# A change to a kernel

A Trainium2 kernel in raw Bass. Each change is traced through the code before it is run; then its result is given, and at the end why.

## The inputs

From the reference program:

~~~python
D_MODEL = 1024
BATCH = 1
SEQ = 512
DEPTH = 2
DEC_BATCH = 8
DEC_SEQ = 4
PAST_LEN = 1024
PAGE_SIZE = 128
N_BRANCH = 4
D_BR = D_MODEL // N_BRANCH
HEAD_DIM = 64
N_HEADS = D_BR // HEAD_DIM
CONV_W = 3
POOL_WINDOWS = (2, 4, 8, 16)
POOL_GROUP = D_BR // len(POOL_WINDOWS)
POOL_CTX = max(POOL_WINDOWS) - 1
RANK_W = D_MODEL // 16
RANK_A = D_MODEL // 16
RANK_G = D_MODEL // 8
D_CONV_IN = 3 * D_BR
D_RWKV_IN = 3 * D_BR + RANK_W + RANK_A + RANK_G
D_POOL_IN = D_BR
D_SB_IN = 3 * D_BR
D_IN = D_CONV_IN + D_RWKV_IN + D_POOL_IN + D_SB_IN
IN_SPLITS = (D_CONV_IN, D_CONV_IN + D_RWKV_IN, D_CONV_IN + D_RWKV_IN + D_POOL_IN)
RWKV_SPLITS = (D_BR, 2 * D_BR, 3 * D_BR, 3 * D_BR + RANK_W, 3 * D_BR + RANK_W + RANK_A)
D_FF = ((8 * D_MODEL // 3 + 127) // 128) * 128
N_MOD = 9
SB_BLOCK = 128
SB_BIAS_INIT = -8.0
EPS = 1e-6
LNX_EPS = 64e-5
kernel_name = 'hybrid_conv_rwkv7_pool_stickbreak_step'
~~~

The reference program's inputs, by name, type and shape:

~~~text
x_prompt: float32 [1, 512, 1024]
x_sample: float32 [8, 4, 1024]
c_prompt: float32 [1, 1024]
c_sample: float32 [8, 1024]
cache_k: float32 [2, 80, 128, 4, 64]
cache_v: float32 [2, 80, 128, 4, 64]
page_table: int32 [8, 8]
state_conv: float32 [2, 8, 2, 256]
state_shift: float32 [2, 8, 1024]
state_wkv: float32 [2, 8, 4, 64, 64]
state_pool: float32 [2, 8, 15, 256]
ada_w: float32 [2, 1024, 9216]
ada_b: float32 [2, 9216]
norm_g: float32 [2, 3, 1024]
w_ffn_up: float32 [2, 2, 1024, 5632]
w_ffn_down: float32 [2, 2, 2816, 1024]
w_in: float32 [2, 1024, 2816]
conv_w: float32 [2, 3, 256]
rwkv_mu: float32 [2, 1024]
rwkv_w0: float32 [2, 256]
rwkv_w2: float32 [2, 64, 256]
rwkv_a0: float32 [2, 256]
rwkv_a2: float32 [2, 64, 256]
rwkv_g2: float32 [2, 128, 256]
rwkv_k_k: float32 [2, 256]
rwkv_k_a: float32 [2, 256]
rwkv_r_k: float32 [2, 256]
rwkv_lnx_g: float32 [2, 256]
rwkv_lnx_b: float32 [2, 256]
pool_w: float32 [2, 4, 64, 64]
pool_scale: float32 [2, 256]
q_norm_g: float32 [2, 64]
k_norm_g: float32 [2, 64]
sb_bias: float32 [2, 4]
w_gate: float32 [2, 4, 1024, 1024]
w_branch: float32 [2, 4, 256, 1024]
w_out: float32 [2, 1024, 1024]
~~~

## The kernel

This version passes the check below. Parts that the changes do not touch are left out, as marked.

~~~python
from contextlib import ExitStack
import numpy as np
import concourse.bass as bass
from concourse import mybir
F32 = mybir.dt.float32
I32 = mybir.dt.int32
ALU = mybir.AluOpType
ACT = mybir.ActivationFunctionType
P = 128
D_MODEL, DEPTH = 1024, 2
KT = D_MODEL // P
TP, NSEQ, TD = 512, 8, 4
TS = NSEQ * TD
T = TP + TS
HALF = T // 2
NTT = TP // P
D_BR, HD, NH = 256, 64, 4
FF = 2816
FT = FF // P
DOWN_K = FT // 2
# ... lines 21 to 23 left out
CH = 64
# ... lines 25 to 33 left out
IDENT, ONES, BIAS = 0, P, 2 * P
MASKS = BIAS + 4
(BLK, TRI, CAUS, CNEG) = [MASKS + P * i for i in range(4)]
(M16U, M16L, E32L, E64L, SU64, LE64, ID64) = [MASKS + 4 * P + CH * i for i in range(7)]
# ... lines 38 to 44 left out
NCST = SEQM + NSEQ
# ... lines 46 to 50 left out
    for at, m in ((IDENT, i == j), (ONES, i >= 0), (BLK, same(HD)), (TRI, i >= j), (CAUS, i < j)):
        c[:, at:at + P] = m
    for at, m in ((M16U, same(16) & (i < j)), (M16L, same(16) & (i > j)),
                  (E32L, same(32) & ~same(16) & (i > j)), (E64L, same(64) & ~same(32) & (i > j)),
                  (SU64, i < j), (LE64, i <= j), (ID64, i == j)):
# ... lines 56 to 63 left out
    earlier = (seq[:, None] == k // TD) & (k % TD < q[:, None])
# ... lines 65 to 108 left out
    before = [(a, b, c) for a in range(DEPTH) for b in range(2) for c in range(1, PAIRS + 1)
              if (a, b, c) < (l, f, r) and chunk_of(a, b, c) is not None]
# ... lines 111 to 114 left out
    before = [1 for a in range(DEPTH) for b in range(3) if (a, b) < (l, n) and norm_chunk(a, b) is not None]
# ... lines 116 to 126 left out
    per, base = len(POOL_STEPS) + 4, f * POOL_PAIRS
# ... lines 128 to 137 left out
SEVEN_CHUNKS = (DOWN_CHUNKS, ((0, 4),), DOWN_CHUNKS)
# ... lines 139 to 170 left out
    def __init__(self, sem, per_layer, credit=0, unit=1):
        self.sem, self.per_layer, self.credit, self.unit = sem, per_layer, credit, unit
    def upto(self, layer, n):
        return layer * (self.per_layer * self.unit) + (n * self.unit + self.credit)
def build(nc, xT, cT, cst_d, lp_d, pages_d, w_ada, w_up, w_down, w_in, w_gate, w_branch, w_out,
          cache_d, o_y, o_k, o_v, o_conv, o_shift, o_wkv, o_pool):
    ctx = ExitStack()
    with ctx:
# ... lines 179 to 188 left out
        cst = sb("cst", [P, NCST])
# ... lines 190 to 202 left out
        def carve(at, *shape):
            n = int(np.prod(shape))
            v = ws[:, at:at + n]
            if len(shape) == 2:
                v = v.rearrange("p (a b) -> p a b", a=shape[0])
            if len(shape) == 3:
                v = v.rearrange("p (a b c) -> p a b c", a=shape[0], b=shape[1])
            if len(shape) == 4:
                v = v.rearrange("p (a b c d) -> p a b c d", a=shape[0], b=shape[1], c=shape[2])
            return v, at + n
        CR = 4 * 1024
        cache, at = carve(0, 4, 4, 256)
# ... lines 215 to 247 left out
        at = CR
        Bt, at = carve(at, 2, P)
        ARt, _ = carve(at, 2, 2, P)
        At, at = carve(at, 2, P)
        Rt, at = carve(at, 2, P)
        Kt_, at = carve(at, 2, P)
        Bp, at = carve(at, 2, P)
        Kp, at = carve(at, 2, P)
        mat0 = at
        MA, at = carve(at, 4, CH)
        MB, at = carve(at, 4, CH)
        MC, at = carve(at, 4, CH)
        MD, at = carve(at, 4, CH)
# ... lines 261 to 266 stand in the diff
        xt2 = proj[:, 20:22, :]
        kkv, bv = proj[:, 8:10, :], proj[:, 10:12, :]
        gg, bon = proj[:, 12:14, :], proj[:, 14:16, :]
        e1, at = carve(0, 2, T)
        e3, at = carve(at, 2, T)
        e2, at = carve(at, 2, T)
        sig_d, at = carve(at, 2, HALF)
        prod_d, at = carve(at, HALF)
        assert at <= CR
        yb = y[:, 2:4, :]
        k_turned, q_turned = (masked_room[:, 1024 * i:1024 * i + 1024].rearrange("p (f n) -> p f n", f=2) for i in range(2))
        wb = masked_room[:, :]
        E64 = wb[:, 0:256].rearrange("p (h n) -> p h n", h=4)
        LakT = wb[:, 256:512].rearrange("p (h n) -> p h n", h=4)
        MrbT = wb[:, 512:768].rearrange("p (h n) -> p h n", h=4)
        MrkT = wb[:, 768:1024].rearrange("p (h n) -> p h n", h=4)
        xtf = xt2.rearrange("p f n -> p (f n)")
        turned, vt, r0 = xtf[:, 0:512], xtf[:, 512:768], xtf[:, 768:1024]
        bptok, kptok = xtf[:, 0:256], xtf[:, 256:512]
        rtail = sb("rtail", [P, 3 * 256 + 4 + 16])
        sat = rtail[:, 0:256]
        sbd = rtail[:, 256:512].rearrange("p (f n) -> p f n", f=2)
        stmp = rtail[:, 512:768].rearrange("p (f n) -> p f n", f=2)
# ... lines 290 to 322 left out
        ps = ctx.enter_context(nc.psum_tensor("ps", [P, 8, 512], F32))
# ... lines 324 to 357 left out
        def slot(h):
            return 2 * (h % 2) + h // 2
# ... lines 360 to 372 left out
        def settled(bank=None):
# ... lines 374 to 377 left out
        def col(at, n=1):
# ... lines 379 to 383 left out
        def across(v, n):
            return v.unsqueeze(1).to_broadcast([v.shape[0], n, v.shape[1]])
# ... lines 386 to 464 left out
        RW_PE, RW_DVE, RW_ACT = 10 + 2 * 3 + 1, 8 + 2 * 2 + 1, 6 + 2
# ... lines 466 to 468 left out
        rw_pe = signal("rwkv_tile_products", NTT * RW_PE)
        rw_dve = signal("rwkv_tile_vector", NTT * RW_DVE)
        rw_act = signal("rwkv_tile_scalar", NTT * RW_ACT)
# ... lines 472 to 487 left out
        def _(sp_):
# ... lines 489 to 491 left out
            sp_.dma_start(cst[:, 0:MASKS], cst_d[:, 0:MASKS]).then_inc(const_loaded.sem, 16)
# ... lines 493 to 544 left out
            for l in range(DEPTH):
                sp_.wait_ge(mix_done.sem, mix_done.upto(l, 0))
                sp_.wait_ge(wkv_stored.sem, wkv_stored.upto(l, 0))
                for stage, n, _ in STAGES[l]:
                    for i in range(n):
# ... lines 550 to 557 left out
                        if stage == "up0" and i == 18:
                            if l == 0:
                                sp_.dma_start(cst[:, MASKS:NCST], cst_d[:, MASKS:NCST]).then_inc(mask_loaded.sem, 16)
# ... lines 561 to 590 left out
        def _(pool):
            pool.dma_start(pages[:, :], pages_d).then_inc(pages_loaded.sem, 16)
            pool.wait_ge(pages_loaded.sem, 16)
            for l in range(DEPTH):
# ... lines 595 to 602 left out
                def block_sums(stage, place, unit, n):
                    slot, sums = panel_wait(pool, l, stage, place), wsum[unit % 2][:, :, 0:n]
# ... lines 605 to 625 left out
                def inner_sums(f, r, name, to, top, low):
                    nc.gpsimd.tensor_tensor(to[0], low[:, 0:2], low[:, 2:4], ALU.add).then_inc(pr_pool.sem, 1)
                    nc.gpsimd.tensor_tensor(to[2], top[:, 0:2], low[:, 0:2], ALU.subtract).then_inc(pr_pool.sem, 1)
# ... lines 629 to 724 left out
        def _(pe_):
            def mm(out, lhsT, rhs, start=True, stop=True, skip=False):
                return nc.tensor.matmul(out, lhsT, rhs, start=start, stop=stop, skip_group_check=skip)
            def cmat(at, n=P, rows=P):
                return cst[0:rows, at:at + n]
# ... lines 730 to 787 left out
            def ffn(l, f):
# ... lines 789 to 806 left out
                def pair(r):
# ... lines 808 to 814 left out
                    def tok(k0, n0):
# ... lines 816 to 906 left out
                for q in range(SINGLE):
# ... lines 908 to 913 left out
                    def tok(k0, n0):
# ... lines 915 to 951 left out
            def seven(l, d):
                f, chunks, half_rows = d // 2, SEVEN_CHUNKS[d], (DOWN_K, 4, DOWN_K)[d]
# ... lines 954 to 977 left out
                for p in range(4):
                    for c, (k0, n) in enumerate(chunks):
# ... lines 980 to 986 left out
                        def tok(half, n0):
# ... lines 988 to 1025 left out
            def last_gates(l, fill):
# ... lines 1027 to 1032 left out
                for p in range(4):
# ... lines 1034 to 1037 left out
                    def tok(k0, n0):
# ... lines 1039 to 1077 left out
            for l in range(DEPTH):
# ... lines 1079 to 1110 left out
                tile(0, cmat(BLK), 0, sqk, 3, 1).then_inc(qk_sum.sem, 1)
# ... lines 1112 to 1146 left out
                def scores(h):
                    ft, po = h // 2, HD * (h % 2)
                    own, other = slice(po, po + HD), slice(HD - po, P - po)
# ... lines 1150 to 1191 left out
                for h in range(NH):
                    po = HD * (h % 2)
                    pe_.wait_ge(at_dve.sem, at_dve.upto(l, 3 * h + 2))
                    def within(kt):
                        b, c0, w = SEG[kt]
                        mm(ps[:, b, c0:c0 + w], cmat(TRI), sp[:, OFF[kt]:OFF[kt] + w], start=True, stop=kt == NTT - 1,
                           skip=True)
# ... lines 1199 to 1231 left out
                nc.tensor.transpose(ps[0:TS, 0, 0:P], zn[:, :], cmat(IDENT)).then_inc(se_pe.sem, 1)
# ... lines 1233 to 1245 left out
                nc.tensor.transpose(ps[:, 7, 0:P], own1, cmat(IDENT)).then_inc(se_pe.sem, 1)
# ... lines 1247 to 1262 left out
                for ft in range(2):
                    low_rank(ft, slice(64, 128), ft)
                low_rank(3, slice(0, 64), 0).then_inc(rp_pe.sem, 1)
                fills(2, 3)
                pe_.wait_ge(rp_act.sem, rp_act.upto(l, 4))
                low_rank(3, slice(0, 64), 1)
# ... lines 1269 to 1271 left out
                fills(3, 4)
                pe_.wait_ge(rp_act.sem, rp_act.upto(l, 6))
                pe_.wait_ge(rp_dve.sem, rp_dve.upto(l, 2))
                for ft in range(2):
                    m = tile(ft, cmat(BLK), 0, bon, ft, 1)
                m.then_inc(rp_pe.sem, 1)
                fills(4, 5)
                pe_.wait_ge(rp_dve.sem, rp_dve.upto(l, 4))
                for ft in range(2):
# ... lines 1281 to 1306 stand in the diff
                            r, at = slice(HD * q, HD * q + HD), n * 2 * TS + ft * TS
                            m = mm(ps[0:TS, q, at:at + TS], lhsT[r, ft, 0:TS], rhs[r, ft, 0:TS])
                    return m
                def small_heads(b, lhsT, rhs):
                    for h in range(NH):
                        m = mm(ps[0:TS, b, h * TS:h * TS + TS], lhsT[0:TS, h, 0:TS], rhs[0:TS, h, 0:TS])
                    return m
                for tt in range(NTT):
                    def piece(k):
                        fill(8 * tt + 8 + k // 2, 5 * (k % 2), 5 * (k % 2) + 5)
                    def tile_dve(n):
                        return rw_dve.upto(l, n + tt * RW_DVE)
                    def tile_act(n):
# ... lines 1320 to 1402 stand in the diff
                pe_.wait_ge(rs_dve.sem, rs_dve.upto(l, 1))
                pe_.wait_ge(rw_dve.sem, rw_dve.upto(l, rw_dve.per_layer))
                small(0, Bt, At)
                small(1, At, Bt)
                small(2, Kt_, At)
                small(3, Bt, Rt)
                small(4, Kt_, Rt)
                for ft in range(2):
                    nc.tensor.transpose(ps[0:TS, 2, ft * P:ft * P + P], Bp[:, ft, 0:TS], cmat(IDENT))
                    nc.tensor.transpose(ps[0:TS, 2, 256 + ft * P:256 + ft * P + P], Kp[:, ft, 0:TS],
                                        cmat(IDENT))
                for ft in range(2):
                    m = nc.tensor.transpose(ps[0:TS, 3, ft * P:ft * P + P], v_[:, ft, TP:T], cmat(IDENT))
# ... lines 1416 to 1420 left out
                m = small_heads(0, MA, MB)
# ... lines 1422 to 1428 left out
                for h in range(NH):
                    ft, po = h // 2, HD * (h % 2)
# ... lines 1431 to 1449 left out
                for h in range(NH):
                    ft, po = h // 2, HD * (h % 2)
                    o, c2 = ps[po:po + HD, 7, 2 * TS + ft * TS:2 * TS + ft * TS + TS], slice(h * HD, h * HD + HD)
# ... lines 1453 to 1455 left out
                for q in range(2):
                    pe_.wait_ge(rs_dve.sem, rs_dve.upto(l, 5 + q))
                    for h in range(NH):
                        ft, po = h // 2, HD * (h % 2)
# ... lines 1460 to 1478 left out
        def _(act):
            own = [0]
            def link(layer, ins):
                own[0] += 1
                ins.then_inc(act_own.sem, 1)
                act.wait_ge(act_own.sem, act_own.upto(layer, own[0]))
            def f(out, in_, func, **kw):
                return nc.scalar.activation(out, in_, func, **kw)
            def log_and_exp_tables():
                nc.scalar.preload_act_table_set("natural_log_exp_and_others")
            def copy_modulation(l, chunk, done, number, bank=6):
                act.wait_ge(done.sem, done.upto(0, number))
                act.wait_ge(mod_pe.sem, mod_pe.upto(l, chunk))
                f(turned_mod, ps[:, bank, 0:256], ACT.Copy).then_inc(mod_act.sem, 1)
# ... lines 1493 to 1499 left out
            def seven(l, d):
                chunks = len(SEVEN_CHUNKS[d])
                if d < 2 or l + 1 < DEPTH:
                    log_and_exp_tables()
                for p in range(4):
                    act.wait_ge(wi_pe.sem, wi_pe.upto(l, 7 * unit_of(SEVEN[d], chunks * p + chunks - 1) + 1))
# ... lines 1506 to 1511 left out
                    f(first_out, ps[:, seven_bank(d, p, 0), 0:HALF], ACT.Copy).then_inc(dn_act.sem, 1)
# ... lines 1513 to 1537 left out
            def ffn(l, n):
                norm(l, 2 * n)
                def pair(r):
# ... lines 1541 to 1543 left out
                    for a in range(2):
# ... lines 1545 to 1547 left out
                        f(pair_first[:, HALF * a:HALF * a + HALF], ps[:, 3 * a, 0:HALF], ACT.Copy).then_inc(pr_act.sem, 1)
# ... lines 1549 to 1554 left out
                for q in range(SINGLE):
# ... lines 1556 to 1559 left out
                    f(first_out, ps[:, bx, 0:HALF], ACT.Copy).then_inc(wi_act.sem, 1)
# ... lines 1561 to 1572 left out
            for l in range(DEPTH):
# ... lines 1574 to 1594 left out
                f(vtok[0:TS, 4, :], ps[0:TS, 6, 0:256], ACT.Copy).then_inc(vt_act.sem, 1)
# ... lines 1596 to 1608 left out
                for h in range(NH):
# ... lines 1610 to 1615 left out
                    else:
                        act.wait_ge(at_pe.sem, at_pe.upto(l, 3 * NH))
                    po = HD * (h % 2)
                    f(y[po:po + HD, 6 + h // 2, 0:TP], ps[po:po + HD, 3, :], ACT.Copy).then_inc(at_act.sem, 1)
# ... lines 1620 to 1632 left out
                f(bk[:, 0:512], ps[:, 6, :], ACT.Copy).then_inc(se_act.sem, 1)
# ... lines 1634 to 1647 left out
                for ft in range(2):
                    m = f(halves(bv[:, ft, :]), pair(ft), ACT.Sigmoid, bias=col(A0 + ft))
                m.then_inc(rp_act.sem, 1)
                f(halves(e1[:, 0, :]), pair(3), ACT.Sigmoid, bias=col(W0)).then_inc(rp_act.sem, 1)
                gates(2, 3)
                act.wait_ge(rp_pe.sem, rp_pe.upto(l, 2))
                f(halves(e1[:, 1, :]), pair(3), ACT.Sigmoid, bias=col(W0 + 1)).then_inc(rp_act.sem, 1)
                for ft in range(2):
                    m = f(halves(gg[:, ft, :]), pair(ft), ACT.Copy)
                m.then_inc(rp_act.sem, 1)
                gates(3, 4)
                log_and_exp_tables()
                act.wait_ge(rp_dve.sem, rp_dve.upto(l, 3))
                link(l, f(xt2[:, :, :], xt2[:, :, :], ACT.Ln))
                f(xt2[:, :, :], xt2[:, :, :], ACT.Exp, scale=-0.5).then_inc(rp_act.sem, 1)
                act.wait_ge(rp_dve.sem, rp_dve.upto(l, 5))
                f(e2, e2, ACT.Exp)
                f(e1, e3, ACT.Exp)
                f(e3, e3, ACT.Exp, scale=-1.0).then_inc(rp_act.sem, 1)
                gates(4, 8)
# ... lines 1668 to 1698 stand in the diff
                f(turned[0:TS, :], ps[0:TS, 2, :], ACT.Copy)
                f(vt[0:TS, :], ps[0:TS, 3, 0:256], ACT.Copy).then_inc(rs_act.sem, 1)
                gates(40, 41)
                act.wait_ge(rs_pe.sem, rs_pe.upto(l, 3))
                f(r0[0:TS, :], ps[0:TS, 2, 0:256], ACT.Copy).then_inc(rs_act.sem, 1)
                gates(41, 42)
                act.wait_ge(rs_pe.sem, rs_pe.upto(l, 4))
                f(sat[0:TS, :], ps[0:TS, 1, 0:256], ACT.Copy).then_inc(rs_act.sem, 1)
                gates(42, 45)
# ... lines 1708 to 1710 left out
                for q in range(2):
                    rows = slice(HD * q, HD * q + HD)
                    act.dma_start(o_wkv[l, rows, :, 0, :], sbd[rows, :, rows])\
# ... lines 1714 to 1722 left out
                for p in range(4):
# ... lines 1724 to 1729 left out
                    f(first_out, ps[:, 0, 0:HALF], ACT.Copy).then_inc(gb_act.sem, 1)
# ... lines 1731 to 1734 left out
                    for k, to, got in ((3, gt[:, 1, HALF:T], third_out), (4, gt[:, 1, 0:HALF], fourth_out),
                                       (5, gt[:, 0, HALF:T], second_out)):
                        act.wait_ge(gb_dve.sem, gb_dve.upto(l, 5 * p + k))
                        f(to, got, ACT.Sigmoid).then_inc(gb_act.sem, 1)
# ... lines 1739 to 1742 left out
        def _(dve):
            V = nc.vector
            own = [0]
            def link(layer, ins):
                own[0] = own[0] + 1
                ins.then_inc(vec.sem, 1)
                dve.wait_ge(vec.sem, vec.upto(layer, own[0]))
            def tt_(out, a, b, op):
                return V.tensor_tensor(out, a, b, op)
# ... lines 1752 to 1779 left out
            def first_hidden_sums(l, n, a, b):
                dve.wait_ge(h_done.sem, h_done.upto(l, n * FT + DOWN_K + min(b, 4)))
                for j in range(a, b):
                    i, k = j // 4, j % 4
                    to, low = hid_sum(0, i, k), DOWN_K + k
# ... lines 1785 to 1811 left out
            def seven(l, d):
                gate, chunks = (16, 40, 64)[d], len(SEVEN_CHUNKS[d])
# ... lines 1814 to 1821 left out
                for p in range(4):
# ... lines 1823 to 1825 left out
                    def bank(j):
# ... lines 1827 to 1834 left out
                    tt_(second_out, first_out, bank(1), ADD).then_inc(dn_dve.sem, 1)
                    products(3)
                    tt_(third_out, first_out, bank(2), ADD).then_inc(dn_dve.sem, 1)
# ... lines 1838 to 1841 left out
                    tt_(fourth_out, third_out, bank(3), ADD).then_inc(dn_dve.sem, 1)
                    products(5)
                    drained(3)
                    tt_(second_out, fourth_out, bank(4), ADD).then_inc(dn_dve.sem, 1)
# ... lines 1846 to 1848 left out
                    tt_(third_out, third_out, bank(5), ADD).then_inc(dn_dve.sem, 1)
                    tt_(fourth_out, fourth_out, bank(5), ADD).then_inc(dn_dve.sem, 1)
# ... lines 1851 to 1854 left out
                    tt_(third_out, third_out, bank(6), ADD).then_inc(dn_dve.sem, 1)
# ... lines 1856 to 1858 left out
            def keep_modulation(l, chunk):
                dve.wait_ge(mod_pe.sem, mod_pe.upto(l, chunk + 1))
                got = ps[:, 7, 0:256].rearrange("p (c j n) -> p c j n", c=2, j=4)[:, :, :, 0:9]
                at = 8 * MOD_ORDER[chunk]
                to = mod[:, at:at + 8, :].rearrange("p (j c) n -> p c j n", c=2)
                bias = lp[:, ADAB + at:ADAB + at + 8].rearrange("p (j c) -> p c j", c=2)
                tt_(to, got, bias.unsqueeze(3).to_broadcast([P, 2, 4, 9]), ADD).then_inc(mod_done.sem, 1)
            def modulation_factors(l, chunks, norms, gates):
                dve.wait_ge(mod_done.sem, mod_done.upto(l, chunks))
# ... lines 1868 to 1877 left out
            def ffn(l, n):
# ... lines 1879 to 1887 left out
                def pair(r):
                    def blocks(v, a, b):
                        return v[:, QUARTER * a:QUARTER * b].rearrange("p (b n) -> p b n", n=QUARTER)
                    def got(bank, a, b):
                        return ps[:, bank, QUARTER * a:QUARTER * b]
                    def front(name, frm, to, main, other):
                        pair_pe(dve, l, n, r, name + ".1")
                        tt_(to[:, 0:QUARTER], frm[:, 0:QUARTER], got(main, 0, 1), ADD).then_inc(pr_dve.sem, 1)
                        pair_dve(dve, l, n, r, name + ".1")
                        tt_(to[:, 0:QUARTER], to[:, 0:QUARTER], got(main, 1, 2), ADD).then_inc(pr_dve.sem, 1)
                        pair_pe(dve, l, n, r, name + ".2")
                        tt_(blocks(to, 2, 4), blocks(frm, 2, 4), across(got(other, 0, 1), 2), ADD).then_inc(pr_dve.sem, 1)
# ... lines 1900 to 1902 left out
                        tt_(to[:, 3 * QUARTER:T], to[:, 3 * QUARTER:T], got(other, 1, 2), ADD).then_inc(pr_dve.sem, 1)
                    def rear(name, to, main):
                        pair_pe(dve, l, n, r, name + ".3")
                        pair_dve(dve, l, n, r, name + ".5")
                        tt_(blocks(to, 1, 4), blocks(to, 1, 4), across(got(main, 0, 1), 3), ADD).then_inc(pr_dve.sem, 1)
# ... lines 1908 to 1910 left out
                    def half(v, a):
                        return v[:, HALF * a:HALF * a + HALF]
# ... lines 1913 to 1935 left out
                    for a in range(2):
                        pair_pe(dve, l, n, r, ("M5a", "M5b")[a])
                        tt_(half(pair_c22, a), half(pair_third, a), ps[:, 2 + 3 * a, 0:HALF], ADD).then_inc(pr_dve.sem, 1)
# ... lines 1939 to 1946 left out
                    for a in range(2):
                        dve.wait_ge(part.sem, part.upto(0, PART0[l][f"up{n}"] + 2 * r + a + 1))
                        tt_(half(pair_second, a), half(pair_second, a), ps[:, 2 + 3 * a, 0:HALF], ADD).then_inc(pr_dve.sem, 1)
# ... lines 1950 to 2054 left out
            def qk_norm(l):
                dve.wait_ge(qk_rt.sem, qk_rt.upto(l, 1))
                k, q = proj[:, P_K:P_K + 2, :], proj[:, P_Q:P_Q + 2, :]
                stt(k, k, col(KN), sqk[:, 2:4, :], MUL, MUL).then_inc(kn_ready.sem, 1)
# ... lines 2059 to 2088 left out
            def attention(l):
                def logits(h):
# ... lines 2091 to 2093 left out
                    ts(zb[:, :], bank_run(0), col(SBB + h), ADD).then_inc(at_dve.sem, 1)
# ... lines 2095 to 2125 left out
                def sample_exponents():
# ... lines 2127 to 2129 left out
                    tt_(zn[:, :], zn[:, :], cst[:, NEWN:NEWN + TS], ADD).then_inc(se_dve.sem, 1)
                logits(0)
                dve.wait_ge(se_pe.sem, se_pe.upto(l, 1))
                ts(zn[:, :], ps[:, 7, 0:TS], col(SBR), ADD).then_inc(se_dve.sem, 1)
# ... lines 2134 to 2155 left out
                V.tensor_copy(newT[0:TS, :], ps[0:TS, 0, 0:P]).then_inc(se_dve.sem, 1)
# ... lines 2157 to 2193 left out
            def rwkv_pre(l):
# ... lines 2195 to 2215 left out
                for ft in range(2):
                    m = V.tensor_tensor_scan(e3[:, ft, :], cst[:, SCANM:SCANM + T], e1[:, ft, :], 0.0, MUL, ADD)
# ... lines 2218 to 2223 left out
                for ft in range(2):
                    m = stt(bon[:, ft, :], r_[:, ft, :], col(RK + ft), k_[:, ft, :], MUL, MUL)
                m.then_inc(rp_dve.sem, 1)
                tt_(e2, e3, e1, SUB).then_inc(rp_dve.sem, 1)
                merges(l, 4, 5)
                dve.wait_ge(rp_act.sem, rp_act.upto(l, 7))
                link(l, tt_(kkv, kkv, xt2, MUL))
                tt_(bv, kkv, bv, MUL)
                dve.wait_ge(rp_pe.sem, rp_pe.upto(l, 4))
                for ft in range(2):
                    m = tt_(halves(bon[:, ft, :]), pair(ft), halves(v_[:, ft, :]), MUL)
                m.then_inc(rp_dve.sem, 1)
                merges(l, 5, 6)
# ... lines 2237 to 2242 stand in the diff
                tt_(Rt[:, :, 0:n], r_[:, :, c], e1[:, :, c], MUL)
                tt_(Bt[:, :, 0:n], bv[:, :, c], e3[:, :, c], MUL)
# ... lines 2245 to 2251 stand in the diff
            def flat(v):
                return v.rearrange("p h n -> p (h n)")
            def rwkv_tiles(l):
                for tt in range(NTT):
                    def tile_pe(n):
# ... lines 2257 to 2268 stand in the diff
                        merges(l, 6, 8)
# ... lines 2270 to 2325 stand in the diff
                def sbank(b):
                    return ps[0:TS, b, 0:P].rearrange("p (h n) -> p h n", h=NH)
                def masked(o, n, at):
                    got = ps[0:TS, 0:2, n * 2 * TS:n * 2 * TS + 2 * TS].rearrange("p q (f n) -> p q f n", f=2)
                    mask = cst[0:TS, at:at + TS].unsqueeze(1).unsqueeze(1).to_broadcast([TS, 2, 2, TS])
                    return tt_(small(o).rearrange("p (q f) n -> p q f n", q=2), got, mask, MUL)
                ends = e1[:, :, TP:T].rearrange("p f (s t) -> p f s t", s=NSEQ)[:, :, :, TD - 1]
                scaled(l, slice(TP, T), TS, (pends, ends), NSEQ).then_inc(rs_dve.sem, 1)
                merges(l, 39, 40)
                dve.wait_ge(rs_pe.sem, rs_pe.upto(l, 1))
                link(l, masked(MA, 0, S4U))
                masked(MB, 1, S4L)
                tt_(small(ME), small(MA), across(cst[0:TS, IDENT:IDENT + TS], NH), ADD)
                masked(LakT, 2, S4U)
                masked(MrbT, 3, LE4)
                masked(MrkT, 4, LE4).then_inc(rs_dve.sem, 1)
                dve.wait_ge(rs_pe.sem, rs_pe.upto(l, 2))
                V.tensor_copy(small(MD), sbank(0))
                V.tensor_copy(stmp[:, :, 0:TS], ps[:, 7, 0:2 * TS].rearrange("p (f n) -> p f n", f=2))\
# ... lines 2345 to 2347 left out
                tt_(small(MF), small(ME), sbank(0), ADD).then_inc(rs_dve.sem, 1)
# ... lines 2349 to 2351 left out
                tt_(sam[0:TS], across(sat[0:TS, :], NSEQ), seqm, MUL).then_inc(rs_dve.sem, 1)
# ... lines 2353 to 2355 left out
                tt_(sam[0:TS], across(vt[0:TS, :], NSEQ), seqm, MUL).then_inc(rs_dve.sem, 1)
# ... lines 2357 to 2362 left out
            def gate_sums(l, i):
                def to(i, n=4):
                    return hid_sums[0][:, 4 * i:4 * i + n, :]
                b11, b12, b21, b22 = u[:, 0:4, 0:HALF], u[:, 0:4, HALF:T], u[:, 4:8, 0:HALF], u[:, 4:8, HALF:T]
                if i == 0:
                    tt_(to(0), b12, b11, SUB).then_inc(g_sums.sem, 1)
                elif i == 1:
                    dve.wait_ge(g_sums.sem, g_sums.upto(l, 1))
                    tt_(to(1), b22, to(0), SUB).then_inc(g_sums.sem, 1)
                elif i == 2:
                    tt_(to(2), b22, b12, SUB).then_inc(g_sums.sem, 1)
                else:
                    dve.wait_ge(fill_sum.sem, fill_sum.upto(l, FILLS))
                    dve.wait_ge(g_sums.sem, g_sums.upto(l, 2))
                    tt_(to(3, 3), b21[:, 0:3], to(1, 3), SUB).then_inc(g_sums.sem, 1)
# ... lines 2378 to 2422 left out
            def group_norm(l):
                dve.wait_ge(wkv_ready.sem, wkv_ready.upto(l, 1))
                V.memset(pause_col(), 0.0).then_inc(gn_dve.sem, 1)
# ... lines 2426 to 2429 left out
                tt_(e2, yb, yb, MUL).then_inc(gn_dve.sem, 1)
# ... lines 2431 to 2440 left out
                tt_(yb, yb, gg, MUL).then_inc(mix_done.sem, 1)
# ... lines 2442 to 2444 left out
                V.memset(pause_col(), 0.0).then_inc(cache_used.sem, 4)
            for sg in (h_done, x_done, fill_gate, fill_sum, cache_used, part, mix_done, stored, wkv_stored):
                V.memset(pause_col(), 0.0).then_inc(sg.sem, sg.credit)
# ... lines 2448 to 2473 left out
def kernel(**a):
# ... lines 2475 to 2532 left out
    def rows(v):
# ... lines 2534 to 2548 left out
~~~

## The check

Each version is built for the chip and then run in the instruction-level simulator with its race detector on. The run must end, and the outputs must be finite and agree with the reference within bounds. A version can fail by a data race, a semaphore race, a deadlock, NaN or inf, wrong values, a read of memory that it has not written, or a refusal by the build. The simulator fills memory that was never written with NaN and refuses most reads of bytes that still belong to an earlier tile.

## Change 1, to the kernel above

~~~diff
--- before.py
+++ after.py
@@ -261,6 +261,7 @@
         ME, at = carve(at, 4, CH)
         MF, at = carve(at, 4, CH)
         ET32, at = carve(at, 4, CH)
+        ME1, at = carve(at, 2, CH)
         sam, _ = carve(mat0, NSEQ, 256)
         assert at <= 10760, at
         r_, k_, v_ = y[:, 2:4, :], proj[:, 16:18, :], proj[:, 18:20, :]
@@ -1281,26 +1282,31 @@
                     m = tile(ft, cmat(BLK), 0, bon, ft, 1)
                 m.then_inc(rp_pe.sem, 1)
                 fills(5, 8)
-                def by_chunk(b, lhsT, rhs):
-                    for h in range(NH):
+                def half(i):
+                    return slice(CH * i, CH * i + CH)
+                def by_channel(b, at, lhsT, rhs, chunks=(0, 1), crossed=False):
+                    for c in chunks:
+                        for ft in range(2):
+                            for q in range(2):
+                                to = 1 - ft if crossed else ft
+                                m = mm(ps[half(to), b + (q ^ to), at + c * CH:at + c * CH + CH],
+                                       lhsT[half(q), ft, half(c)], rhs[half(q), ft, half(c)])
+                    return m
+                def by_chunk(b, at, lhsT, rhs, crossed=True):
+                    for g in range(2):
                         for c in range(2):
-                            rows = slice(CH * c, CH * c + CH)
-                            m = mm(ps[rows, b, h * CH:h * CH + CH], lhsT[rows, h, :], rhs[rows, h, :])
+                            for i in range(2):
+                                across_, own = c and crossed, half(i)
+                                col = at + (0 if crossed else c * P) + g * CH
+                                m = mm(ps[half(1 - i if across_ else i), b + across_, col:col + CH],
+                                       lhsT[own, 2 * c + g, :], rhs(own, c, g))
                     return m
-                def by_channel(b, n, lhsT, rhs):
-                    for ft in range(2):
-                        for c in range(2):
-                            for q in range(2):
-                                r, rows, at = slice(HD * q, HD * q + HD), slice(CH * c, CH * c + CH), n * P + ft * CH
-                                m = mm(ps[rows, b + q, at:at + CH], lhsT[r, ft, rows], rhs[r, ft, rows])
-                    return m
-                def turn_chunks(b, v):
-                    for h in range(NH):
-                        for c in range(2):
-                            rows = slice(CH * c, CH * c + CH)
-                            m = mm(ps[rows, b, h * CH:h * CH + CH], v[rows, h, :],
-                                   cst[rows, IDENT + CH * c:IDENT + CH * c + CH])
-                    return m
+                def matrix(v):
+                    return lambda own, c, g: v[own, 2 * c + g, :]
+                def first_rows(own, c, g):
+                    return ME1[own, 1 - g, :] if c else ME[own, g, :]
+                def identity(own, c, g):
+                    return cst[own, ID64:ID64 + CH]
                 def small(n, lhsT, rhs):
                     for ft in range(2):
                         for q in range(2):
@@ -1320,83 +1326,86 @@
                         return rw_act.upto(l, n + tt * RW_ACT)
                     pe_.wait_ge(rw_dve.sem, tile_dve(1))
                     by_channel(0, 0, Bt, At)
-                    by_channel(0, 1, At, Bt).then_inc(rw_pe.sem, 1)
-                    by_channel(2, 0, Kt_, At)
-                    by_channel(2, 1, Bt, Rt)
-                    for ft in range(2):
-                        nc.tensor.transpose(ps[:, 7, ft * P:ft * P + P], Bp[:, ft, :], cmat(IDENT))
-                        nc.tensor.transpose(ps[:, 7, 256 + ft * P:256 + ft * P + P], Kp[:, ft, :], cmat(IDENT))
-                    for ft in range(2):
-                        m = nc.tensor.transpose(ps[:, 6, ft * P:ft * P + P], stmp[:, ft, :], cmat(IDENT))
+                    by_channel(0, P, At, Bt)
+                    by_channel(0, 2 * P, Bt, At, (1,), True).then_inc(rw_pe.sem, 1)
+                    for bank, at, v in ((2, 0, Bp), (2, 2 * P, Kp), (3, 0, stmp)):
+                        for c in range(2):
+                            m = nc.tensor.transpose(ps[:, bank, at + c * P:at + c * P + P], v[:, c, :], cmat(IDENT))
                     m.then_inc(rw_pe.sem, 1)
                     piece(0)
+                    pe_.wait_ge(rw_act.sem, tile_act(1))
                     pe_.wait_ge(rw_dve.sem, tile_dve(2))
-                    by_chunk(0, MB, MA)
-                    by_chunk(1, MA, MB).then_inc(rw_pe.sem, 1)
+                    by_chunk(0, 0, MB, matrix(MA))
+                    by_chunk(2, 0, MA, matrix(MB)).then_inc(rw_pe.sem, 1)
                     piece(1)
                     pe_.wait_ge(rw_act.sem, tile_act(2))
                     pe_.wait_ge(rw_dve.sem, tile_dve(3))
-                    by_chunk(0, MD, ME)
-                    by_chunk(1, MD, MC)
-                    by_chunk(7, MC, MD).then_inc(rw_pe.sem, 1)
+                    by_chunk(0, 0, MD, first_rows)
+                    by_channel(0, 2 * P, Kt_, At)
+                    by_chunk(2, 0, MD, matrix(MC))
+                    by_chunk(2, P, MC, matrix(MD)).then_inc(rw_pe.sem, 1)
                     piece(2)
                     pe_.wait_ge(rw_act.sem, tile_act(3))
                     pe_.wait_ge(rw_dve.sem, tile_dve(4))
-                    by_chunk(0, MB, MF)
-                    by_channel(2, 1, Kt_, Rt)
-                    by_chunk(1, MA, MB).then_inc(rw_pe.sem, 1)
+                    by_chunk(0, 0, MB, matrix(MF), False)
+                    by_channel(0, 2 * P, Bt, Rt)
+                    by_chunk(2, 0, MA, matrix(MB), False).then_inc(rw_pe.sem, 1)
                     piece(3)
                     pe_.wait_ge(rw_act.sem, tile_act(4))
                     pe_.wait_ge(rw_dve.sem, tile_dve(5))
-                    by_chunk(0, MC, ME).then_inc(rw_pe.sem, 1)
+                    by_chunk(0, 0, MC, matrix(ME), False)
+                    by_channel(0, 2 * P, Kt_, Rt).then_inc(rw_pe.sem, 1)
                     piece(4)
                     pe_.wait_ge(rw_dve.sem, tile_dve(6))
                     for q, (ET, xa) in enumerate(((ET32, MF), (E64, ME))):
                         if q:
                             pe_.wait_ge(rw_dve.sem, tile_dve(7))
-                        by_chunk(0, ET, xa)
-                        turn_chunks(1, xa).then_inc(rw_pe.sem, 1)
+                        by_chunk(2, 0, ET, matrix(xa))
+                        by_chunk(2, P, xa, identity).then_inc(rw_pe.sem, 1)
                         piece(5 + 2 * q)
                         pe_.wait_ge(rw_act.sem, tile_act(5 + q))
-                        by_chunk(2 if q else 7, MB, MA).then_inc(rw_pe.sem, 1)
+                        by_chunk(0, 0, MB, matrix(MA)).then_inc(rw_pe.sem, 1)
                         piece(6 + 2 * q)
                     for c in range(2):
-                        rows = slice(CH * c, CH * c + CH)
+                        def token_cols(q):
+                            return slice(c * P + q * HD, c * P + q * HD + HD)
                         pe_.wait_ge(rw_dve.sem, tile_dve(8 + 2 * c))
-                        for h in range(NH):
-                            mm(ps[rows, 0, h * HD:h * HD + HD], LakT[rows, slot(h), :],
-                               vt[rows, h * HD:h * HD + HD], start=h == 0, stop=False, skip=True)
-                        for h in range(NH):
-                            ft, own = h // 2, slice(HD * (h % 2), HD * (h % 2) + HD)
-                            mm(ps[own, 6 + c, 256 + ft * CH:256 + ft * CH + CH], sbd[own, ft, own], Rt[own, ft, rows],
-                               start=ft == 0, stop=False, skip=True)
+                        for q in range(2):
+                            for ft in range(2):
+                                mm(ps[half(ft), 0, q * HD:q * HD + HD], LakT[half(ft), 2 * c + (q ^ ft), :],
+                                   vt[half(ft), token_cols(q)], start=q == 0, stop=False, skip=True)
                         for ft in range(2):
-                            m = mm(ps[rows, 0, ft * P:ft * P + P], At[:, ft, rows], sbd[:, ft, :],
+                            for q in range(2):
+                                mm(ps[half(q), 2 + ft, c * CH:c * CH + CH], sbd[half(q), ft, half(q)],
+                                   Rt[half(q), ft, half(c)], start=c == 0, stop=False, skip=True)
+                        for ft in range(2):
+                            m = mm(ps[half(ft), 0, 0:P], At[:, ft, half(c)], sbd[:, ft, :],
                                    start=False, skip=True)
                         m.then_inc(rw_pe.sem, 1)
                         piece(9 + 3 * c)
                         pe_.wait_ge(rw_act.sem, tile_act(7 + c))
-                        for h in range(NH):
-                            m = mm(ps[rows, 1, h * HD:h * HD + HD], MF[rows, slot(h), :],
-                                   r0[rows, h * HD:h * HD + HD])
+                        for q in range(2):
+                            for ft in range(2):
+                                m = mm(ps[half(ft), 1, q * HD:q * HD + HD], MF[half(ft), 2 * c + (q ^ ft), :],
+                                       r0[half(ft), token_cols(q)])
                         m.then_inc(rw_pe.sem, 1)
                         piece(10 + 3 * c)
                         pe_.wait_ge(rw_dve.sem, tile_dve(9 + 2 * c))
                         for tok, v in ((bptok, sat), (kptok, vt)):
-                            for h in range(NH):
-                                own, c2 = slice(HD * (h % 2), HD * (h % 2) + HD), slice(h * HD, h * HD + HD)
-                                m = mm(ps[own, 3, c2], tok[rows, c2], v[rows, c2], start=v is sat and h < 2,
-                                       stop=v is vt, skip=True)
+                            for q in range(2):
+                                for ft in range(2):
+                                    m = mm(ps[half(q), ft, P:P + HD], tok[half(ft), token_cols(q)],
+                                           v[half(ft), token_cols(q)], start=v is sat, stop=v is vt, skip=True)
                         m.then_inc(rw_pe.sem, 1)
                         if c == 0:
                             piece(11)
                     for v, w in ((sat, MrbT), (vt, MrkT)):
-                        for h in range(NH):
-                            ft, po = h // 2, HD * (h % 2)
-                            for c in range(2):
-                                rows, at = slice(CH * c, CH * c + CH), 256 + ft * CH
-                                m = mm(ps[po:po + HD, 6 + c, at:at + CH], v[rows, h * HD:h * HD + HD],
-                                       w[rows, slot(h), :], start=False, stop=v is vt, skip=True)
+                        for c in range(2):
+                            for q in range(2):
+                                for ft in range(2):
+                                    m = mm(ps[half(q), 2 + ft, c * CH:c * CH + CH],
+                                           v[half(ft), c * P + q * HD:c * P + q * HD + HD], w[half(ft), 2 * c + (q ^ ft), :],
+                                           start=False, stop=v is vt, skip=True)
                     m.then_inc(rw_pe.sem, 1)
                     piece(14)
                     piece(15)
@@ -1668,31 +1677,31 @@
                 for tt in range(NTT):
                     def tile_pe(n):
                         return rw_pe.upto(l, n + tt * RW_PE)
-                    def flat(v):
-                        return v.rearrange("p h n -> p (h n)")
+                    def by_chunks(v):
+                        return v.rearrange("p (c g) n -> p c (g n)", c=2)
                     def gate(k):
                         gates(8 * tt + 8 + k, 8 * tt + 9 + k)
+                    def copy_two():
+                        f(by_chunks(MA), ps[:, 2:4, 0:P], ACT.Copy)
+                        f(by_chunks(MB), ps[:, 2:4, P:2 * P], ACT.Copy).then_inc(rw_act.sem, 1)
                     act.wait_ge(rw_pe.sem, tile_pe(2))
-                    f(turned, ps[:, 7, :], ACT.Copy)
-                    f(vt, ps[:, 6, 0:256], ACT.Copy).then_inc(rw_act.sem, 1)
+                    f(turned, ps[:, 2, :], ACT.Copy)
+                    f(vt, ps[:, 3, 0:256], ACT.Copy).then_inc(rw_act.sem, 1)
                     act.wait_ge(rw_pe.sem, tile_pe(3))
-                    f(flat(MD), ps[:, 1, 0:256], ACT.Copy).then_inc(rw_act.sem, 1)
+                    f(by_chunks(MD), ps[:, 2:4, 0:P], ACT.Copy).then_inc(rw_act.sem, 1)
                     gate(0)
                     act.wait_ge(rw_pe.sem, tile_pe(4))
-                    f(flat(MA), ps[:, 1, 0:256], ACT.Copy)
-                    f(flat(MB), ps[:, 7, 0:256], ACT.Copy).then_inc(rw_act.sem, 1)
+                    copy_two()
                     act.wait_ge(rw_pe.sem, tile_pe(5))
-                    f(flat(MC), ps[:, 1, 0:256], ACT.Copy).then_inc(rw_act.sem, 1)
+                    f(MC.rearrange("p h n -> p (h n)"), ps[:, 2, 0:2 * P], ACT.Copy).then_inc(rw_act.sem, 1)
                     gate(1)
                     for q in range(2):
                         act.wait_ge(rw_pe.sem, tile_pe(7 + 2 * q))
-                        f(flat(MA), ps[:, 0, 0:256], ACT.Copy)
-                        f(flat(MB), ps[:, 1, 0:256], ACT.Copy).then_inc(rw_act.sem, 1)
+                        copy_two()
                         gate(2 + q)
                     for c in range(2):
-                        rows = slice(CH * c, CH * c + CH)
                         act.wait_ge(rw_pe.sem, tile_pe(11 + 3 * c))
-                        f(r0[rows, :], ps[rows, 0, 0:256], ACT.Copy).then_inc(rw_act.sem, 1)
+                        f(r0[:, c * P:c * P + P], ps[:, 0, 0:P], ACT.Copy).then_inc(rw_act.sem, 1)
                         gate(4 + 2 * c)
                         gate(5 + 2 * c)
                 act.wait_ge(rs_pe.sem, rs_pe.upto(l, 1))
@@ -2237,6 +2246,8 @@
                 dve.wait_ge(rp_act.sem, rp_act.upto(l, 8))
                 dve.wait_ge(wkv_stored.sem, wkv_stored.upto(l, 0))
                 link(l, V.memset(sbd[:, :, :], 0.0))
+            def chunk_first(v):
+                return v.rearrange("p c (f n) -> p f c n", f=2)
             def scaled(l, c, n, ends, split):
                 V.tensor_copy(*ends)
                 stt(At[:, :, 0:n], kkv[:, :, c], -1.0, e2[:, :, c], MUL, MUL)
@@ -2245,7 +2256,7 @@
                 link(l, tt_(Kt_[:, :, 0:n], k_[:, :, c], e3[:, :, c], MUL))
                 e, k = ends[0], split
                 for o, i in ((Bp, Bt), (Kp, Kt_)):
-                    m = tt_(o[:, :, 0:n].rearrange("p f (c n) -> p f c n", c=k),
+                    m = tt_(chunk_first(o) if k == 2 else o[:, :, 0:n].rearrange("p f (c n) -> p f c n", c=k),
                             i[:, :, 0:n].rearrange("p f (c n) -> p f c n", c=k),
                             e.unsqueeze(3).to_broadcast([P, 2, k, n // k]), MUL)
                 return m
@@ -2257,12 +2268,17 @@
                         dve.wait_ge(rw_pe.sem, rw_pe.upto(l, n + tt * RW_PE))
                     def merge(k):
                         fill_merge(l, 8 * tt + 8 + k)
-                    def masked(o, b, n, at):
-                        got = ps[:, b:b + 2, n * P:n * P + P].rearrange("p q (f n) -> p q f n", f=2)
+                    def masked(o, n, at):
+                        got = ps[:, 0:2, n * P:n * P + P].rearrange("p g (c n) -> p c g n", c=2)
                         mask = cst[:, at:at + CH].unsqueeze(1).unsqueeze(1).to_broadcast([P, 2, 2, CH])
-                        return tt_(o.rearrange("p (q f) n -> p q f n", q=2), got, mask, MUL)
+                        return tt_(o.rearrange("p (c g) n -> p c g n", c=2), got, mask, MUL)
+                    def by_chunks(v):
+                        return v.rearrange("p (c g) n -> p c (g n)", c=2)
+                    def added(to, v, crossed=True):
+                        got = ps[:, 0:2, 0:P] if crossed else ps[:, 0, 0:2 * P].rearrange("p (c n) -> p c n", c=2)
+                        return tt_(by_chunks(to), by_chunks(v), got, ADD)
                     c = slice(tt * P, tt * P + P)
-                    V.tensor_copy(stmp[:, :, :], v_[:, :, c])
+                    V.tensor_copy(chunk_first(stmp), v_[:, :, c].rearrange("p f (c n) -> p f c n", c=2))
                     ends = e1[:, :, c].rearrange("p f (c n) -> p f c n", c=2)[:, :, :, CH - 1]
                     scaled(l, c, P, (pend, ends), 2).then_inc(rw_dve.sem, 1)
                     if tt == 0:
@@ -2270,56 +2286,55 @@
                     else:
                         fill_merge(l, 8 * tt + 7)
                     tile_pe(1)
-                    masked(MA, 0, 0, M16U)
-                    masked(MB, 0, 1, M16L)
-                    masked(ET32, 0, 1, E32L)
-                    masked(E64, 0, 1, E64L).then_inc(rw_dve.sem, 1)
+                    masked(MA, 0, M16U)
+                    masked(MB, 1, M16L)
+                    tt_(ME1, ps[:, 0:2, 2 * P + CH:3 * P], across(cst[:, M16U:M16U + CH], 2), MUL)
+                    masked(ET32, 1, E32L)
+                    masked(E64, 1, E64L).then_inc(rw_dve.sem, 1)
                     dve.wait_ge(rw_dve.sem, rw_dve.upto(l, 2 + tt * RW_DVE))
                     tt_(ME, MA, across(cst[:, ID64:ID64 + CH], NH), ADD)
+                    tt_(ME1, ME1, across(cst[:, ID64:ID64 + CH], 2), ADD)
                     tile_pe(3)
-                    V.tensor_copy(flat(MC), ps[:, 0, 0:256]).then_inc(rw_dve.sem, 1)
-                    masked(LakT, 2, 0, SU64)
-                    masked(MrbT, 2, 1, LE64)
+                    V.tensor_copy(by_chunks(MC), ps[:, 0:2, 0:P]).then_inc(rw_dve.sem, 1)
+                    dve.wait_ge(rw_dve.sem, rw_dve.upto(l, 3 + tt * RW_DVE))
                     tile_pe(4)
-                    tt_(flat(MF), flat(ME), ps[:, 0, 0:256], ADD).then_inc(rw_dve.sem, 1)
+                    added(MF, ME)
+                    masked(LakT, 2, SU64).then_inc(rw_dve.sem, 1)
                     merge(0)
                     tile_pe(5)
                     dve.wait_ge(rw_dve.sem, rw_dve.upto(l, 4 + tt * RW_DVE))
-                    tt_(flat(ME), flat(MF), ps[:, 0, 0:256], ADD).then_inc(rw_dve.sem, 1)
-                    masked(MrkT, 2, 1, LE64)
+                    added(ME, MF, False)
+                    masked(MrbT, 2, LE64).then_inc(rw_dve.sem, 1)
                     tile_pe(6)
                     dve.wait_ge(rw_dve.sem, rw_dve.upto(l, 5 + tt * RW_DVE))
-                    tt_(flat(MF), flat(ME), ps[:, 0, 0:256], ADD).then_inc(rw_dve.sem, 1)
+                    added(MF, ME, False)
+                    masked(MrkT, 2, LE64).then_inc(rw_dve.sem, 1)
                     merge(1)
                     tile_pe(8)
                     dve.wait_ge(rw_dve.sem, rw_dve.upto(l, 6 + tt * RW_DVE))
-                    tt_(flat(ME), flat(MF), ps[:, 7, 0:256], ADD).then_inc(rw_dve.sem, 1)
+                    added(ME, MF).then_inc(rw_dve.sem, 1)
                     merge(2)
                     tile_pe(10)
                     dve.wait_ge(rw_dve.sem, rw_dve.upto(l, 7 + tt * RW_DVE))
-                    tt_(flat(MF), flat(ME), ps[:, 2, 0:256], ADD).then_inc(rw_dve.sem, 1)
+                    added(MF, ME).then_inc(rw_dve.sem, 1)
                     merge(3)
                     for ch in range(2):
-                        rows = slice(CH * ch, CH * ch + CH)
                         tt_(stmp[:, :, :], sbd[:, :, :], over(pend[:, :, ch], P), MUL)
                         if ch == 1:
                             merge(5)
                         tile_pe(12 + 3 * ch)
-                        V.tensor_copy(sat[rows, :], ps[rows, 1, 0:256]).then_inc(rw_dve.sem, 1)
+                        V.tensor_copy(sat[:, ch * P:ch * P + P], ps[:, 1, 0:P]).then_inc(rw_dve.sem, 1)
                         if ch == 0:
                             merge(4)
                         tile_pe(13 + 3 * ch)
                         for q in range(2):
                             r = slice(64 * q, 64 * q + 64)
-                            m = tt_(sbd[r, :, r], stmp[r, :, r],
-                                    ps[r, 3, 0:256].rearrange("p (f n) -> p f n", f=2)[:, :, r], ADD)
+                            m = tt_(sbd[r, :, r], stmp[r, :, r], ps[r, 0:2, P:P + HD], ADD)
                         m.then_inc(rw_dve.sem, 1)
                         dve.wait_ge(rw_dve.sem, rw_dve.upto(l, 10 + 2 * ch + tt * RW_DVE))
                     merge(6)
                     tile_pe(17)
-                    V.tensor_copy(yb[:, :, c].rearrange("p f (c n) -> p f c n", c=2),
-                                  ps[:, 6:8, 256:384].rearrange("p c (f n) -> p f c n", f=2))\
-                        .then_inc(rw_dve.sem, 1)
+                    V.tensor_copy(yb[:, :, c], ps[:, 2:4, 0:P]).then_inc(rw_dve.sem, 1)
             def rwkv_sample(l):
                 def small(v):
                     return v[0:TS, :, 0:TS]
~~~

### Trace

1. Hunks in order.
 - Carving: adds `ME1` (2 x 64 columns) after `ET32`.
 - PE helpers: `by_channel` and `by_chunk` choose bank and partition half anew. `turn_chunks` is replaced by `identity`. `first_rows` reads `ME`/`ME1`.
 - PE tile loop: work moves from banks 0-3, 6, 7 to banks 0-3, waits on `tile_act(1)`, and moves the Lak, Mrb and Mrk products.
 - ACT: copies read banks 2:4, and `r0` becomes 128 rows by `c*P` columns.
 - `scaled`: `Bp`/`Kp` are chunk-first for split 2.
 - DVE tile loop: new `masked`, `added`, `ME1`, `sat`, `sbd` and `yb` reads.

2. Space and bounds. `CR`=4096, and six 256-column operands give `mat0`=5632. Seven matrices reach 7424 and `ME1` ends at 7552, below 10760. `sam` already spans 5632:7680, so `ME1` lies inside bytes the sample phase overwrites. `sam` comes after the tiles, and `ME1` is last read in each tile's fourth product. Other overlays of `ws` are in lines left out.

3. Semaphore counts per tile.
 - PE: steps 1-6, then 7, 8, 9, 10, then 11-13, 14-16, then 17. `RW_PE`=17.
 - ACT: `turned`/`vt` 1, MD 2, MA/MB 3, MC 4, the two pairs 5 and 6, `r0` 7 and 8. `RW_ACT`=8.
 - DVE: scaled 1, masks 2, MC 3, LakT 4, MrbT 5, MrkT 6, added 7 and 8, sat/sbd 9-12, yb 13. `RW_DVE`=13.
 
 Every total matches its constant, so tile 3 and layer 1 need no shift. Each wait names an earlier producer: PE `tile_act(1)` needs PE 2, already issued, so no cycle forms.

4. Layout of first products. For head (ft,q), chunk c, `by_channel` writes `half(ft)`, bank q^ft, column c*64. `masked` maps "p g (c n) -> p c g n" to slot 2c+g, so slot 2c+(q^ft). Later reads `LakT[half(ft), 2 * c + (q ^ ft), :]`, `MF[...]` and `w[...]` use the same address.

5. Is chunk 1 lost when crossed? `by_chunk(0, 0, MB, matrix(MA))` puts c=1 from `half(i)` on `half(1-i)`, bank 1. MC and MD thus hold chunk 1 on the opposite half, slot 2+g. Step 4 reads `MD[own]` with own=half(1-ft), and needs the first factor there. Crossed `by_channel` put it at half(1-ft), bank q^(1-ft)=1-g, and `ME1[own, 1 - g, :]` reads exactly that. The output flips back to half(ft), bank 1, and `added(MF, ME)` lines up. MA and MB from MD/MC also flip back.

6. Uncrossed steps 5 and 6 write bank 0 or 2 at c*128+g*64. `added(..., False)` reads `ps[:, 0, 0:2 * P]` split by c, and the MC copy takes `ps[:, 2, 0:2 * P]`. Both agree. In the q loop the ET product (bank 2, columns 0:128) and turned xa (128:256) cross together into MA and MB, and the next product crosses back. `identity` uses `ID64`, which `ME` addition already applies to all 128 partitions; it arrives in the same DMA as `BLK`, which PE uses earlier.

7. Does a column of `ME1` come from unwritten PSUM? Only chunk 1 is computed, at 2P+64:3P, which is exactly the slice read. `tt_(ME1, ME1, ...)` follows `dve.wait_ge` for value 2, which comes with the later E64 mask, so the in-place read sees finished data. PE reads `ME`, `ME1` after value 3.

8. Chunk-first operands. `Bp[:, c, :]` has columns (ft, token), so its transpose has partitions (ft, token) and columns (q, d). Bank 2 takes Bp at 0:256 and Kp at 256:512; bank 3 takes v at 0:256. `turned` and `vt` copies match, and `token_cols(q)` = c*128+q*64 addresses them. `rwkv_sample` passes split `NSEQ`=8, so it keeps the old layout that its `Bp[:, ft, 0:TS]` transposes need.

9. Bank conflicts between engines.
 - Banks 0,1: DVE masks finish at dve 2 before PE step 3; MC at 3 before step 4; then 4, 5, 6, 7, 8 before the following writes.
 - Banks 2,3: ACT 1 before step 3, 2 before step 4, 3 before step 5, 4 before step 7, 5 before step 9 (waited ahead of step 8), 6 before the state product.
 - Bank 0 r0 read: `tile_act(7 + c)` precedes later writes. Bank 1 sat read: `tile_dve(9 + 2 * c)` precedes the state writes into banks 0,1. The sbd read closes at dve 10 before chunk 1.
 - yb reads banks 2,3; the next tile's PE waits for its `tile_dve(1)`, later on DVE.

10. Row tiles in one bank and quadrant. The Trainium skill's PSUM page says two row tiles may not write one bank and quadrant together. Parallel `by_channel` gives bank 0: half0 by row tile 0, half1 by row tile 1; bank 1 the reverse. Crossed `by_chunk` gives the same assignment, as does the crossed `by_channel`. Uncrossed uses row i for half i in one bank. State products pair row ft with bank ft; final products pair row ft with bank 2+ft. Changes of assignment have waits between them.

11. Accumulation bits. A start clears a whole bank over the written quadrants, as that same page describes.
 - LakT: q=0 starts each half(ft); q=1 overwrites cleared columns; the At products then add.
 - Output: c=0 starts banks 2,3 for each half(q). c=1 writes columns 64:128 without start, onto clear bits, and the final products add. Between them only banks 0,1 receive starts (r0, LakT, state). Are `piece` fills in 2,3? Their lines are left out, but the old tile held banks 0-3, 6 and 7 across pieces, bank 3 and bank 2 among them.
 - State: sat starts and vt adds at the same columns; another head's start touches another bank or half.

12. Reuse in SBUF. ACT writes MA at PE 4: the DVE read for ME finished before dve 3, which PE awaited. ACT writes MC at PE 5: PE's reads in step 4 are done. DVE rewrites ME at PE 5 and 8, MF at PE 6 and 10, each past its last PE read. Kt_ and Rt are now read through step 6, Bt through step 5, and Rt later still; the next `scaled` follows `tile_pe(17)`. `sbd` reads `stmp` after PE 13, which itself followed dve 9, later than the `stmp` write.

13. Names and shapes. ACT loses `flat` but spells the rearrange for MC; DVE keeps `flat`. `col` inside `by_chunk` is local there. In the printed PE lines `half` appears otherwise only as a parameter of `tok`. `b + across_` is an integer. Shapes agree: `yb[:, :, c]` is [128,2,128] against `ps[:, 2:4, 0:P]`, and `sbd[r, :, r]` is [64,2,64] against `ps[r, 0:2, P:P + HD]`. Left-out sample lines could name removed helpers, though the printed ones use `small` and `small_heads`.

14. Weighing. No printed line gives a fault. The riskiest new access is the crossed chunk 1 read of `ME1`, closed by `return ME1[own, 1 - g, :] if c` against bank q^to. Next is the output accumulation held in banks 2,3, closed by `start=c==0`. The forecast is that the version passes.

Verdict before the run: it passes the check (chance of passing: 88 in 100).

### Result

The version passed the check. It also gave the right result on a Trainium2 chip.

## Why change 1 passed

A near version failed with a data race:

~~~text
PsumBankConflict: PSUM bank conflict (core 0): PE WRITE(ps) and the earlier PE WRITE(ps) both use PSUM bank 0, partitions 64-95, and nothing orders them: the earlier instruction is PE instruction #2175 and engine PE is only synchronized with PE instructions through #2164. PSUM collision: two Tensor Engine matmuls from different row tiles (stationary operands at SBUF partitions 64 and 0, tiling mode 64x64) write the same PSUM bank quadrant (partitions 64-127 and 64-127) without ordering. The PE array runs different row tiles of one tiling mode concurrently; on trn2 this is NRT error 1004 (PSUM_COLLISION) at 4 or more fp32 columns per matmul and silently wrong sums at 1-2 columns.
[cut]
~~~

From that version to this one (the hunks that bear on the fault; 7 others are left out):

~~~diff
--- before.py
+++ after.py
@@ -1289,21 +1289,22 @@
                         for ft in range(2):
                             for q in range(2):
-                                to = half(1 - ft if crossed else ft)
-                                m = mm(ps[to, b + q, at + c * CH:at + c * CH + CH], lhsT[half(q), ft, half(c)],
-                                       rhs[half(q), ft, half(c)])
+                                to = 1 - ft if crossed else ft
+                                m = mm(ps[half(to), b + (q ^ to), at + c * CH:at + c * CH + CH],
+                                       lhsT[half(q), ft, half(c)], rhs[half(q), ft, half(c)])
                     return m
                 def by_chunk(b, at, lhsT, rhs, crossed=True):
-                    for q in range(2):
+                    for g in range(2):
                         for c in range(2):
                             for i in range(2):
-                                to, own = half(1 - i if c and crossed else i), half(i)
-                                m = mm(ps[to, b + c, at + q * CH:at + q * CH + CH], lhsT[own, 2 * c + q, :],
-                                       rhs(own, c, q))
+                                across_, own = c and crossed, half(i)
+                                col = at + (0 if crossed else c * P) + g * CH
+                                m = mm(ps[half(1 - i if across_ else i), b + across_, col:col + CH],
+                                       lhsT[own, 2 * c + g, :], rhs(own, c, g))
                     return m
                 def matrix(v):
-                    return lambda own, c, q: v[own, 2 * c + q, :]
-                def first_rows(own, c, q):
-                    return ME1[own, q, :] if c else ME[own, q, :]
-                def identity(own, c, q):
+                    return lambda own, c, g: v[own, 2 * c + g, :]
+                def first_rows(own, c, g):
+                    return ME1[own, 1 - g, :] if c else ME[own, g, :]
+                def identity(own, c, g):
                     return cst[own, ID64:ID64 + CH]
                 def small(n, lhsT, rhs):
@@ -1341,5 +1342,5 @@
                     pe_.wait_ge(rw_dve.sem, tile_dve(3))
                     by_chunk(0, 0, MD, first_rows)
-                    by_channel(0, P, Kt_, At)
+                    by_channel(0, 2 * P, Kt_, At)
                     by_chunk(2, 0, MD, matrix(MC))
                     by_chunk(2, P, MC, matrix(MD)).then_inc(rw_pe.sem, 1)
@@ -1348,5 +1349,5 @@
                     pe_.wait_ge(rw_dve.sem, tile_dve(4))
                     by_chunk(0, 0, MB, matrix(MF), False)
-                    by_channel(0, P, Bt, Rt)
+                    by_channel(0, 2 * P, Bt, Rt)
                     by_chunk(2, 0, MA, matrix(MB), False).then_inc(rw_pe.sem, 1)
                     piece(3)
@@ -1354,5 +1355,5 @@
                     pe_.wait_ge(rw_dve.sem, tile_dve(5))
                     by_chunk(0, 0, MC, matrix(ME), False)
-                    by_channel(0, P, Kt_, Rt).then_inc(rw_pe.sem, 1)
+                    by_channel(0, 2 * P, Kt_, Rt).then_inc(rw_pe.sem, 1)
                     piece(4)
                     pe_.wait_ge(rw_dve.sem, tile_dve(6))
~~~

The easiest place to break was a second group of products written into bank 0 with no wait between. After `by_chunk(0, 0, MD, first_rows)` the PE goes straight to `by_channel(0, 2 * P, Kt_, At)`. The first uses stationary rows `half(1)` for partitions 64-127 of bank 0.

In the near version `by_channel` wrote `ps[to, b + q, ...]`, so row tile 0 also wrote partitions 64-127 of bank 0. That fits the message: stationary operands at 64 and 0, bank 0, nothing ordering them. The pair is likely this one; the groups with `MF` and `ME` had the same pattern.

Now `b + (q ^ to)` sends row tile 1 to the upper half of bank 0 and row tile 0 to its lower half. Crossed `by_chunk` agrees in both banks, and uncrossed `by_chunk` keeps row i on half i of one bank. Slots `2 * c + (q ^ ft)` and `ME1[own, 1 - g, :]` follow the new placement. Where the assignment does change, as in the state products, `tile_dve(9 + 2 * c)` stands between.

The rule is on the PSUM skill page and in the message: different row tiles of one tiling mode may not write one bank quadrant unordered. The message gives error 1004 for the chip; no chip run of the near version is shown.

The trace in hindsight. Step 10 decided it: it compares row tile, bank and half for the `by_channel`, `by_chunk`, state and final products, which is the rule the near version broke. It does not list the `LakT`, `MF` and `sbd` products, whose placement changes also have waits before them. Step 5 closes the matching slot change for `ME1`. Recounted: 17, 8 and 13 signals per tile, `ME1` ending at column 7552, and the slice 320:384 it reads. Step 11 rests on left-out lines for the banks used by the `piece` fills, and steps 2 and 13 leave other overlays and sample lines unseen; the passing check and chip run settle those doubts for this version. Step 14 ranks the `ME1` read as riskiest, while the near version failed on the row tiles.

To carry over. When small matmuls of 64 rows are repacked into fewer PSUM banks, tabulate for each unordered run of them which row tile writes each bank and partition half, and check that no quadrant gets two.
